# A change to a kernel

A Trainium2 kernel in raw Bass. Each change is traced through the code before it is run; then its result is given, and at the end why.

## The inputs

From the reference program:

~~~python
D_MODEL = 1024
BATCH = 1
SEQ = 2048
DEPTH = 1
N_META = 16
RWKV_WIDTH = D_MODEL // 2
HEAD_DIM = 64
RWKV_HEADS = RWKV_WIDTH // HEAD_DIM
W_LORA = 64
A_LORA = 64
G_LORA = 128
RWKV_PROJ = 3 * RWKV_WIDTH + W_LORA + A_LORA + G_LORA
RWKV_SPLITS = [RWKV_WIDTH, 2 * RWKV_WIDTH, 3 * RWKV_WIDTH, 3 * RWKV_WIDTH + W_LORA, 3 * RWKV_WIDTH + W_LORA + A_LORA]
GN_EPS = 64e-5
S5_WIDTH = D_MODEL // 2
S5_GROUP = 16
S5_GROUPS = S5_WIDTH // S5_GROUP
S5_STATE = 64
N_BRANCH = 2
PROJ_WIDTH = RWKV_PROJ + S5_WIDTH + N_BRANCH * D_MODEL
D_FF = 2816
CONV_W = 3
RMS_EPS = 1e-6
kernel_name = "rwkv7_s5_gated_hybrid_block"
~~~

The reference program's inputs, by name, type and shape:

~~~text
x: float32 [1, 2048, 1024]
meta_tokens: float32 [16, 1024]
norm_mix_pre: float32 [1, 1024]
norm_mix_post: float32 [1, 1024]
w_in: float32 [1, 1024, 4352]
rwkv_shift_mu: float32 [1, 1792]
rwkv_w0: float32 [1, 512]
rwkv_w_up: float32 [1, 64, 512]
rwkv_a0: float32 [1, 512]
rwkv_a_up: float32 [1, 64, 512]
rwkv_g_up: float32 [1, 128, 512]
rwkv_k_k: float32 [1, 512]
rwkv_k_a: float32 [1, 512]
rwkv_r_k: float32 [1, 8, 64]
rwkv_ln_gain: float32 [1, 512]
rwkv_ln_bias: float32 [1, 512]
rwkv_w_branch: float32 [1, 512, 1024]
s5_lambda_re: float32 [1, 32, 64]
s5_lambda_im: float32 [1, 32, 64]
s5_log_dt: float32 [1, 32]
s5_b_re: float32 [1, 32, 64, 16]
s5_b_im: float32 [1, 32, 64, 16]
s5_c_re: float32 [1, 32, 16, 64]
s5_c_im: float32 [1, 32, 16, 64]
s5_d: float32 [1, 512]
s5_w_glu: float32 [1, 512, 2048]
w_out: float32 [1, 1024, 1024]
norm_ffn_pre: float32 [1, 1024]
norm_ffn_post: float32 [1, 1024]
ffn_w_up: float32 [1, 1024, 5632]
ffn_conv_w: float32 [1, 3, 2816]
ffn_conv_b: float32 [1, 2816]
ffn_w_down: float32 [1, 2816, 1024]
~~~

## The kernel

This version passes the check below. Parts that the changes do not touch are left out, as marked.

~~~python
import math
from contextlib import ExitStack
import concourse.bass as bass
from concourse import mybir
F32 = mybir.dt.float32
F32R = mybir.dt.float32r
BF16 = mybir.dt.bfloat16
ALU = mybir.AluOpType
ACT = mybir.ActivationFunctionType
P = 128
D_MODEL, SEQ, N_META = 1024, 2048, 16
T = N_META + SEQ
KD = D_MODEL // P
SLOTS = 2
RMS_EPS, GN_EPS = 1e-6, 64e-5
RWKV_WIDTH, HEAD_DIM = D_MODEL // 2, 64
PAIRS = RWKV_WIDTH // P
RWKV_PROJ = 3 * RWKV_WIDTH + 256
CHUNK = 64
CHUNKS = -(-T // CHUNK)
ROLE_A, ROLE_B, ROLE_K, ROLE_R, ROLE_V = range(5)
S5_GROUPS, S5_GROUP, S5_STATE = 32, 16, 64
S5_CHUNK = P // S5_GROUP
# ... lines 24 to 30 stand in the diff
N_BLOCKS = 6
N_TOK = T // N_BLOCKS
COLUMNS = (("mu", M_RWKV), ("w0", PAIRS), ("a0", PAIRS), ("k_k", PAIRS), ("k_a", PAIRS), ("r_k", PAIRS), ("ln_g", PAIRS),
           ("ln_b", PAIRS), ("mix_pre", KD), ("ffn_pre", KD), ("conv_w", CONV_W * M_FF), ("conv_b", M_FF))
COL = {name: sum(n for _, n in COLUMNS[:j]) for j, (name, _) in enumerate(COLUMNS)}
N_COLS = sum(n for _, n in COLUMNS)
ROUNDER = 1.5 * 2.0 ** 23
def two_pi_parts():
    parts, rest = [], 2 * math.pi
    for bits in (8, 10):
        unit = 2.0 ** (math.floor(math.log2(rest)) - bits + 1)
        parts.append(math.floor(rest / unit) * unit)
        rest -= parts[-1]
    return parts + [rest]
TWO_PI_PARTS = two_pi_parts()
def norm_transpose(nc, name, sems, psum, src, x_hi, x_lo, gain, ident):
    rows_loaded, squares_done, std_ready, rstd_ready, rows_normed, turned, gained_ready, hi_ready, lo_ready, \
        eps_ready = sems(name, [("rows_loaded", 2), "squares_done", "std_ready", "rstd_ready", "rows_normed",
                                "turned", "gained_ready", "hi_ready", "lo_ready", "eps_ready"])
    with ExitStack() as ctx:
        sb = lambda n, shape, dt: ctx.enter_context(nc.sbuf_tensor(f"{name}_{n}", shape, dt))
        rows = sb("rows", [NT_ROWS, SLOTS, D_MODEL], F32)
        normed = sb("normed", [NT_ROWS, SLOTS, D_MODEL], F32)
        squares = sb("squares", [NT_ROWS, SLOTS, D_MODEL], BF16)
        stat = sb("stat", [NT_ROWS, SLOTS, 3], F32)
        eps = sb("eps", [NT_ROWS, 1], F32)
        gained = sb("gained", [P, SLOTS, KD, NT_ROWS], F32)
        block = ctx.enter_context(nc.Block())
        PAIRS_OF_TILES = T // NT_ROWS // SLOTS
        def turned_ps(u):
            return psum[:, 2 * u:2 * u + 2, 0:4 * NT_ROWS].rearrange("p b (k t) -> p b k t", k=4)
        LAST = PAIRS_OF_TILES - 1
# ... lines 63 to 74 left out
        def _(sp):
            with sp.Fori(0, PAIRS_OF_TILES) as i:
                for u in range(SLOTS):
                    sp.wait_ge(rows_normed, 2 * i + u + 1)
                    sp.dma_start(rows[:, u, :], src[bass.ds((2 * i + u) * NT_ROWS, NT_ROWS), :]).then_inc(rows_loaded[u], 16)
        @block.scalar
        def _(act):
            nc.scalar.preload_act_table(ACT.Sqrt)
            act.wait_ge(eps_ready, 1)
            def statistics(s, u, i):
                act.wait_ge(rows_loaded[u], 16 * i + 16)
                act.wait_ge(rows_normed, s + 1)
                nc.scalar.activation(squares[:, u, :], rows[:, u, :], ACT.Square, accum_out=stat[:, u, 0:1]).then_inc(squares_done, 1)
                act.wait_ge(squares_done, s + 1)
                nc.scalar.activation(stat[:, u, 1:2], stat[:, u, 0:1], ACT.Sqrt, scale=1.0 / D_MODEL, bias=eps[:]).then_inc(std_ready, 1)
            def split(s, u, i):
                act.wait_ge(gained_ready, s + 1 + SLOTS)
                nc.scalar.activation(x_hi[:, :, bass.ds(s * NT_ROWS, NT_ROWS)], gained[:, u], ACT.Copy).then_inc(hi_ready, 1)
            tiles(act, statistics, split)
        @block.vector
        def _(dve):
# ... lines 96 to 99 left out
            def norm(s, u, i):
# ... lines 101 to 103 left out
                dve.wait_ge(turned, s + 1)
                nc.vector.tensor_scalar(normed[:, u, :], rows[:, u, :], stat[:, u, 2:3], None, ALU.mult).then_inc(rows_normed, 1)
            def split(s, u, i):
                dve.wait_ge(turned, s + 1 + SLOTS)
                dve.wait_ge(lo_ready, s + 1)
                nc.vector.tensor_tensor(gained[:, u].rearrange("p (b k) t -> p b k t", b=2), turned_ps(u),
                                        gain.rearrange("p (b k) -> p b k", b=2).unsqueeze(3).broadcast_to([P, 2, 4, NT_ROWS]), ALU.mult).then_inc(gained_ready, 1)
                dve.wait_ge(hi_ready, s + 1)
                nc.vector.tensor_tensor(x_lo[:, :, bass.ds(s * NT_ROWS, NT_ROWS)], gained[:, u],
                                        x_hi[:, :, bass.ds(s * NT_ROWS, NT_ROWS)].bitcast(F32), ALU.subtract).then_inc(lo_ready, 1)
            tiles(dve, norm, split)
        @block.tensor
        def _(pe):
            pe.sem_inc(turned, SLOTS)
            with pe.Fori(0, PAIRS_OF_TILES) as i:
                for u in range(SLOTS):
                    pe.wait_ge(rows_normed, 2 * i + u + 1 + SLOTS)
                    pe.wait_ge(gained_ready, 2 * i + u + 1)
                    for k in range(KD):
# ... lines 123 to 132 stand in the diff
        w_hi = sb("w_hi", [P, SLOTS, KD, P], F32R)
        w_lo = sb("w_lo", [P, SLOTS, KD, P], F32R)
# ... lines 135 to 166 stand in the diff
                        store(2 * i - 2 + u, u)
            for u in range(SLOTS):
                store_gate(2 * LAST + u, u)
            for u in range(SLOTS):
                sp.wait_ge(stored[u], 16 * (M_RWKV + M_GATE) // 2 + 16)
# ... lines 172 to 178 stand in the diff
                    pe.wait_ge(evacuated, m * N_BLOCKS + n + 1)
                    cols = slice(n * N_TOK, (n + 1) * N_TOK)
                    for k in range(KD):
                        for w, x in ((w_hi, x_hi), (w_hi, x_lo), (w_lo, x_hi)):
                            mm = nc.tensor.matmul(psum[:, n, 0:N_TOK], w[:, u, k, :], x[:, k, cols],
                                                  start=(k == 0 and w is w_hi and x is x_hi), stop=(k == KD - 1 and w is w_lo))
                    mm.then_inc(products_done, 1)
            tile_loop(pe, tile)
        @block.scalar
        def _(act):
            act.sem_inc(evacuated, N_BLOCKS)
            act.wait_ge(pad_ready, 1)
            def split(m, i, u):
                if u == 0 and isinstance(i, int) and i > LAST:
                    return
                act.wait_ge(weight_loaded[u], 16 * i + 16)
# ... lines 195 to 209 stand in the diff
            tile_loop(act, tile)
        @block.vector
        def _(dve):
            nc.vector.memset(pre[:, :, 0:2], 0.0).then_inc(pad_ready, 1)
            dve.sem_inc(split_lo, SLOTS)
            dve.sem_inc(mixed_ready, SLOTS)
            def split(m, i, u):
                if u == 0 and isinstance(i, int) and i > LAST:
                    return
                dve.wait_ge(weight_loaded[u], 16 * i + 16)
# ... lines 220 to 322 stand in the diff
    def __call__(self, instruction):
        instruction.then_inc(self.sem, 1)
        self.n += 1
def s5_scan(nc, name, sems, psum, params, u_in, y_out, ident):
    G, H, C, N = S5_GROUPS, S5_GROUP, S5_CHUNK, S5_CHUNKS
    HG = G // 2
    J = C + 1
    names = ["params_loaded", "act_small", "small_ready", "u_loaded", "tables_built", "e_turned", "e_ready", "kernel_done",
             "kernel_ready", "toeplitz_loaded", "toeplitz_ready", "zeroed", "injected", "inject_used", "state_ready",
             "y_done", "y_ready", "y_turned", "y_flat", "stored", "dve_done", "factors_ready", "pool_done", "out_built"]
    (params_loaded, act_small, small_ready, u_loaded, tables_built, e_turned, e_ready, kernel_done,
     kernel_ready, toeplitz_loaded, toeplitz_ready, zeroed, injected, inject_used, state_ready,
     y_done, y_ready, y_turned, y_flat, stored, dve_done, factors_ready, pool_done, out_built) = sems(name, names)
    with ExitStack() as ctx:
        sb = lambda n, shape, dt=F32: ctx.enter_context(nc.sbuf_tensor(f"{name}_{n}", shape, dt))
# ... lines 338 to 373 left out
        block = ctx.enter_context(nc.Block())
# ... lines 375 to 380 left out
        def _(sp):
            for tile, key in ((lam_re, "lam_re"), (lam_im, "lam_im"), (log_dt, "log_dt"), (skip, "skip"),
                              (b_re, "b_re"), (b_im, "b_im"), (c_re, "c_re"), (c_im, "c_im")):
                sp.dma_start(tile[:], params[key]).then_inc(params_loaded, 16)
            for half in range(2):
                sp.wait_ge(y_done, half * HG)
                sp.dma_start(u[:], u_in[:, half * HG:(half + 1) * HG, :]).then_inc(u_loaded, 16)
                sp.wait_ge(kernel_ready, half + 1)
                sp.wait_ge(zeroed, 1)
                for tau in range(C):
                    sp.dma_start(toeplitz[tau * H:(tau + 1) * H, :, tau * H:], kernel_t[:, :, 0:P - tau * H]).then_inc(toeplitz_loaded, 16)
                for kt in range(2):
                    sp.wait_ge(y_flat, 6 * (2 * half + kt + 1))
                    sp.dma_start(y_out[2 * half + kt], y_cols[:, kt, :]).then_inc(stored, 16)
            sp.wait_ge(stored, 64)
        @block.gpsimd
        def _(pool):
# ... lines 398 to 400 left out
            for half in range(2):
# ... lines 402 to 412 left out
                nc.gpsimd.tensor_tensor(in_2[:], in_2[:], in_tmp[:], ALU.subtract).then_inc(tables_built, 1)
                pool.wait_ge(tables_built, half + 1)
        @block.scalar
        def _(act):
# ... lines 417 to 424 left out
            for half in range(2):
                for j in range(2):
                    act.wait_ge(e_turned, 2 * half + j + 1)
                    nc.scalar.activation(in_t[:, j].rearrange("p (b g) c -> p b (g c)", b=4), psum[:, 4 * j:4 * j + 4, :], ACT.Copy).then_inc(e_ready, 1)
# ... lines 429 to 434 left out
                for kt in range(2):
                    for ct in range(CT):
                        for th in range(2):
# ... lines 438 to 441 left out
                            first = ct * NT_ROWS * C + th * 4
                            dst = y_cols[:, kt, ct * NT_ROWS * C:(ct + 1) * NT_ROWS * C].rearrange("p (c a) -> p a c", a=C)[:, 4 * th:4 * th + 4, :]
                            nc.scalar.activation(dst, psum[:, 6 + e % 2, 0:4 * NT_ROWS].rearrange("p (a c) -> p a c", a=4), ACT.Copy).then_inc(y_flat, 1)
        @block.vector
        def _(dve):
# ... lines 447 to 556 left out
            for half in range(2):
# ... lines 558 to 593 left out
                for g in range(HG):
                    last = nc.vector.scalar_tensor_tensor(toeplitz[:, g, :], ident, skip[:, half * HG + g:half * HG + g + 1], toeplitz[:, g, :], ALU.mult, ALU.add)
# ... lines 596 to 673 left out
def rwkv_prepare(nc, name, sems, psum, proj, lora, cols, prep, bonus_out, gate_out, chunk_decay):
# ... lines 675 to 692 left out
    WIDE = SPAN[0]
    with ExitStack() as ctx:
        sb = lambda n, shape, dt=F32: ctx.enter_context(nc.sbuf_tensor(f"{name}_{n}", shape, dt))
# ... lines 696 to 698 left out
        sig, a, cs, cs_prev, kk, work, bonus, gate = (sb(n, [P, 2, WIDE]) for n in
# ... lines 700 to 705 left out
        block = ctx.enter_context(nc.Block())
        col = lambda key, j: cols[:, COL[key] + j:COL[key] + j + 1]
        def units(first=0, last=UNITS):
# ... lines 709 to 716 left out
        def _(sp):
            tokens = lambda h: slice(START[h], START[h] + SPAN[h])
            def load(s, j, h, n):
                if s >= RKV_SLOTS:
                    sp.wait_ge(bonus_ready, s - RKV_SLOTS + 1)
                sp.dma_start(rkv[:, s % RKV_SLOTS, :, 0:n], proj[j:3 * PAIRS:PAIRS, :, tokens(h)].rearrange("a p t -> p a t")).then_inc(loaded[s % RKV_SLOTS], 16)
# ... lines 723 to 878 left out
def rwkv_chunks(nc, name, sems, psum, prep, v_dram, chunk_decay, masks_dram, bonus_dram, gate_dram, cols, y_out, ident):
# ... lines 880 to 888 left out
    with ExitStack() as ctx:
        sb = lambda n, shape, dt=F32: ctx.enter_context(nc.sbuf_tensor(f"{name}_{n}", shape, dt))
# ... lines 891 to 909 left out
        block = ctx.enter_context(nc.Block())
# ... lines 911 to 932 left out
        def _(sp):
            sp.dma_start(masks[:], masks_dram).then_inc(masks_loaded, 16)
            def load(r, v, t0, n, sem):
                for h in range(2):
                    rows = slice(h * 64, (h + 1) * 64)
                    src = (prep[r] if r < 4 else v_dram)[:, rows, bass.ds(t0, n)]
                    sp.dma_start(roles[rows, v, r, :, h, S - n:S], src.rearrange("j p t -> p j t")).then_inc(sem[v], 16)
# ... lines 940 to 1198 left out
        def _(act):
# ... lines 1200 to 1216 left out
            def u_out(c):
# ... lines 1218 to 1220 left out
            def y_out_of(c):
                at(act, y_done, 1, c, 1)
                done(act, normed, 2, c)
                for h in range(2):
                    rows = slice(h * 64, (h + 1) * 64)
# ... lines 1226 to 1232 left out
            def y_flat_out(c):
                at(act, y_turned, 1, c, 2)
                for h in range(2):
                    rows = slice(h * 64, (h + 1) * 64)
# ... lines 1237 to 1275 left out
def branch_mix(nc, name, sems, psum, ya_dram, yb_dram, w_tiles, gates, mix_out):
    act_loaded, act_split_hi, act_split_lo, weight_loaded, split_hi, split_lo, products_done, sig_ready, mul_done, \
        za_used, mixed_ready, gates_loaded, stored = sems(name, [
            ("act_loaded", 2), "act_split_hi", "act_split_lo", "weight_loaded", "split_hi", "split_lo", "products_done",
            "sig_ready", "mul_done", "za_used", "mixed_ready", ("gates_loaded", 2), ("stored", 2)])
    with ExitStack() as ctx:
        sb = lambda n, shape, dt: ctx.enter_context(nc.sbuf_tensor(f"{name}_{n}", shape, dt))
        y_hi = sb("y_hi", [P, 2, K4, T], F32R)
        y_lo = sb("y_lo", [P, 2, K4, T], F32R)
        weight = sb("weight", [P, 3, K4, P], F32)
        w_hi = sb("w_hi", [P, SLOTS, 3, K4, P], F32R)
        w_lo = sb("w_lo", [P, SLOTS, 3, K4, P], F32R)
        sig = sb("sig", [P, SLOTS, N_TOK], F32)
        term = sb("term", [P, SLOTS, N_TOK], F32)
        gate = sb("gate", [P, 2, T], F32)
        mixed = sb("mixed", [P, SLOTS, T], F32)
        raw_a = sb("raw_a", [P, K4, N_TOK], F32)
        raw = (mixed[:, 1, 0:K4 * N_TOK].rearrange("p (k t) -> p k t", k=K4), raw_a[:])
        block = ctx.enter_context(nc.Block())
        LAST = KD // 2 - 1
        def tile_loop(eng, body, first=0):
            with eng.Fori(first, LAST) as i:
                for u in range(SLOTS):
                    body(2 * i + u, i, u)
            for u in range(SLOTS):
                body(2 * LAST + u, LAST, u)
# ... lines 1302 to 1304 left out
        def _(sp):
# ... lines 1306 to 1312 left out
            def load_gates(m, h):
                cols = slice(h * (T // 2), (h + 1) * (T // 2))
# ... lines 1315 to 1320 left out
            def store(m, u):
# ... lines 1322 to 1345 left out
        def _(pe):
            pe.sem_inc(products_done, SLOTS * 3 * N_BLOCKS)
            def tile(m, i, u):
                pe.wait_ge(split_hi, m + 1)
                pe.wait_ge(split_lo, m + 1)
                for n in range(N_BLOCKS):
                    for j in range(3):
# ... lines 1353 to 1361 left out
                        for k in range(K4):
                            src = 0 if part == 0 else 1
                            cols = slice(n * N_TOK, (n + 1) * N_TOK)
# ... lines 1365 to 1370 left out
        def _(act):
            act.sem_inc(sig_ready, SLOTS)
            def split(m, u):
                if isinstance(m, int) and m >= KD:
                    return
                act.wait_ge(weight_loaded, 16 * m + 16)
                act.wait_ge(products_done, (m + 1) * 3 * N_BLOCKS)
                nc.scalar.activation(w_hi[:, u], weight[:], ACT.Copy).then_inc(split_hi, 1)
# ... lines 1379 to 1384 left out
            def tile(m, i, u):
                split(m + 1, 1 - u)
                for n in range(N_BLOCKS):
                    if isinstance(m, int) and m == 0 and n + 1 < N_BLOCKS:
                        split_activations(n + 1)
                    act.wait_ge(products_done, ((m + SLOTS) * N_BLOCKS + n) * 3 + 1)
                    act.wait_ge(za_used, m * N_BLOCKS + n + 1)
                    nc.scalar.activation(sig[:, n % 2, :], psum[:, bank(n, 0), 0:N_TOK], ACT.Sigmoid).then_inc(sig_ready, 1)
# ... lines 1393 to 1396 left out
        def _(dve):
# ... lines 1398 to 1400 left out
            def split(m, u):
                if isinstance(m, int) and m >= KD:
                    return
                dve.wait_ge(split_hi, m + 1)
                nc.vector.tensor_tensor(w_lo[:, u], weight[:], w_hi[:, u].bitcast(F32), ALU.subtract).then_inc(split_lo, 1)
            split(0, 0)
            def split_activations(n):
                for b in range(2):
                    cols = slice(n * N_TOK, (n + 1) * N_TOK)
# ... lines 1410 to 1412 left out
            def tile(m, i, u):
                split(m + 1, 1 - u)
                dve.wait_ge(stored[u], 16 * i + 16)
                for n in range(N_BLOCKS):
                    cols = slice(n * N_TOK, (n + 1) * N_TOK)
# ... lines 1418 to 1433 left out
def token_projection(nc, name, sems, psum, acts, first_col, w_dram, k_tiles, passes, gain, residual, out, out_first, meta_tile, next_norm=None):
    TILES = SEQ // P
    LAST = TILES // 2 - 1
# ... lines 1437 to 1440 left out
        squares_done, std_ready, rstd_ready, scaled, finished, stored, gain_loaded, eps_ready = sems(name, [
            ("weight_loaded", RAW), "w_hi_done", "w_lo_done", "k_done", "acts_loaded", "acts_hi", "acts_lo",
            "evacuated", ("rows_loaded", 2), "summed", "squares_done", "std_ready", "rstd_ready", "scaled", "finished",
            ("stored", 2), "gain_loaded", "eps_ready"])
    row_squares_done, row_std_ready, row_rstd_ready, row_normed, turned, turned_out = sems(name + "_next", [
        "row_squares_done", "row_std_ready", "row_rstd_ready", "row_normed", "turned", "turned_out"])
    with ExitStack() as ctx:
        sb = lambda n, shape, dt: ctx.enter_context(nc.sbuf_tensor(f"{name}_{n}", shape, dt))
        w_hi = sb("w_hi", [P, k_tiles, D_MODEL], F32R)
        w_lo = sb("w_lo", [P, k_tiles, D_MODEL], F32R)
# ... lines 1451 to 1454 left out
        rows = sb("rows", [P, SLOTS, D_MODEL], F32)
# ... lines 1456 to 1460 left out
        if next_norm:
            next_x, next_gain, ident = next_norm
# ... lines 1463 to 1465 left out
        block = ctx.enter_context(nc.Block())
        def tiles(eng, ahead, body, part, first=0):
# ... lines 1468 to 1491 left out
        def _(sp):
# ... lines 1493 to 1501 left out
            def store(r, u, n, token):
# ... lines 1503 to 1539 left out
        def _(pe):
            pe.sem_inc(k_done, k_tiles)
            for part in range(passes):
                def products(s, r, u, i, n, token):
                    pe.wait_ge(acts_hi, s + 1)
                    pe.wait_ge(acts_lo, s + 2)
                    pe.wait_ge(evacuated, s + 1)
                    for k in range(k_tiles):
                        pe.wait_ge(w_lo_done, part * k_tiles + k + 1)
                        for h in range(2):
                            for a, w in ((a_hi, w_hi), (a_hi, w_lo), (a_lo, w_hi)):
                                mm = nc.tensor.matmul(psum[0:n, 2 * u + h, :], a[:, u, k, 0:n], w[:, k, h * HALF:(h + 1) * HALF],
                                                      start=(k == 0 and a is a_hi and w is w_hi), stop=(k == k_tiles - 1 and a is a_lo))
                        mm.then_inc(k_done, 1)
                def turn(s, r, u, i, n, token):
                    pe.wait_ge(row_normed, r + 1 + SLOTS)
                    pe.wait_ge(turned_out, r + 1)
                    for k in range(KD):
                        mm = nc.tensor.transpose(psum[:, 4 + 2 * u + k // 4, k % 4 * P:k % 4 * P + n], row_normed_buf[0:n, u, k * P:(k + 1) * P], ident[0:n, 0:n])
                    mm.then_inc(turned, 1)
# ... lines 1560 to 1566 left out
        def _(act):
# ... lines 1568 to 1571 left out
            for part in range(passes):
                def split(s, r, u, i, n, token):
                    act.wait_ge(acts_loaded, 16 * s + 16)
                    act.wait_ge(k_done, s * k_tiles if not isinstance(s, int) or s > 1 else k_tiles)
                    nc.scalar.activation(a_hi[:, u, :, 0:n], a_raw[:, :, 0:n], ACT.Copy).then_inc(acts_hi, 1)
# ... lines 1577 to 1609 left out
        def _(dve):
# ... lines 1611 to 1617 left out
            for part in range(passes):
                def split(s, r, u, i, n, token):
                    dve.wait_ge(acts_hi, s + 1)
                    nc.vector.tensor_tensor(a_lo[:, u, :, 0:n], a_raw[:, :, 0:n], a_hi[:, u, :, 0:n].bitcast(F32), ALU.subtract).then_inc(acts_lo, 1)
# ... lines 1622 to 1665 left out
def ffn_up(nc, name, sems, psum, x, x_hi, x_lo, w_tiles, conv_w, conv_b, hidden_out):
    weight_loaded, split_hi, split_lo, products_done, a_evacuated, conv_done, gelu_done, b_used, tap_done, stored = sems(name, [
        "weight_loaded", "split_hi", "split_lo", "products_done", "a_evacuated", "conv_done", "gelu_done", "b_used", "tap_done", ("stored", 2)])
    x_split_hi, x_split_lo = sems(name + "_x", ["x_split_hi", "x_split_lo"])
    with ExitStack() as ctx:
        sb = lambda n, shape, dt: ctx.enter_context(nc.sbuf_tensor(f"{name}_{n}", shape, dt))
        weight = sb("weight", [P, 2, KD, P], F32)
        w_hi = sb("w_hi", [P, SLOTS, 2, KD, P], F32R)
        w_lo = sb("w_lo", [P, SLOTS, 2, KD, P], F32R)
        a_pre = sb("a_pre", [P, T], F32)
        hidden = sb("hidden", [P, SLOTS, SEQ], F32)
        block = ctx.enter_context(nc.Block())
        GROUPS = 2 * N_BLOCKS
        LAST = M_FF // 2 - 1
        def tile_loop(eng, body):
            with eng.Fori(0, LAST) as i:
                for u in range(SLOTS):
                    body(2 * i + u, i, u)
            for u in range(SLOTS):
                body(2 * LAST + u, LAST, u)
# ... lines 1686 to 1689 left out
        def _(sp):
            def load(m):
                sp.wait_ge(split_lo, m + 1)
                sp.dma_start(weight[:], w_tiles[bass.ds(m, 1)].rearrange("o p a k c -> p (o a k) c")).then_inc(weight_loaded, 16)
            def store(m, u):
                sp.wait_ge(b_used, m * N_BLOCKS + 2 * N_BLOCKS)
                sp.dma_start(hidden_out[bass.ds(m, 1)].rearrange("o p t -> p (o t)"), hidden[:, u, :]).then_inc(stored[u], 16)
            for u in range(SLOTS):
                sp.sem_inc(stored[u], 16)
            for u in range(SLOTS):
                load(u)
            with sp.Fori(1, M_FF // 2) as i:
                for u in range(SLOTS):
                    load(2 * i + u)
                    store(2 * i - 2 + u, u)
            for u in range(SLOTS):
                store(2 * LAST + u, u)
            for u in range(SLOTS):
                sp.wait_ge(stored[u], 16 * M_FF // 2 + 16)
        @block.tensor
        def _(pe):
            pe.sem_inc(products_done, SLOTS * GROUPS)
            def tile(m, i, u):
                pe.wait_ge(split_hi, m + 1)
                pe.wait_ge(split_lo, m + 2)
                for part in range(2):
                    for n in range(N_BLOCKS):
# ... lines 1717 to 1731 left out
                        mm.then_inc(products_done, 1)
            tile_loop(pe, tile)
        @block.scalar
        def _(act):
            act.sem_inc(a_evacuated, N_BLOCKS)
            def split(m, i, u):
                if isinstance(i, int) and i > LAST:
                    return
                act.wait_ge(weight_loaded, 16 * m + 16)
                act.wait_ge(products_done, (m + 1) * GROUPS)
                nc.scalar.activation(w_hi[:, u], weight[:], ACT.Copy).then_inc(split_hi, 1)
            def split_x(n):
                nc.scalar.activation(x_hi[:, :, block_cols(n)], x[:, :, block_cols(n)], ACT.Copy).then_inc(x_split_hi, 1)
# ... lines 1745 to 1748 left out
            def tile(m, i, u):
                split(m + 1, i + u, 1 - u)
                act.wait_ge(conv_done, m + 1)
                for n in range(N_BLOCKS):
                    act.wait_ge(products_done, (m + SLOTS) * GROUPS + n + 1)
                    nc.scalar.activation(a_pre[:, n * N_TOK:(n + 1) * N_TOK], psum[:, bank(u, 0, n), 0:N_TOK], ACT.Copy).then_inc(a_evacuated, 1)
                act.wait_ge(conv_done, m + 2)
                nc.scalar.activation(hidden[:, u, :], hidden[:, u, :], ACT.Gelu_apprx_tanh).then_inc(gelu_done, 1)
            tile_loop(act, tile)
        @block.vector
        def _(dve):
            dve.sem_inc(split_lo, 1)
            dve.sem_inc(conv_done, 1)
            dve.sem_inc(b_used, N_BLOCKS)
            def split(m, i, u):
                if isinstance(i, int) and i > LAST:
                    return
                dve.wait_ge(split_hi, m + 1)
                nc.vector.tensor_tensor(w_lo[:, u], weight[:], w_hi[:, u].bitcast(F32), ALU.subtract).then_inc(split_lo, 1)
            def split_x(n):
                dve.wait_ge(x_split_hi, n + 1)
                nc.vector.tensor_tensor(x_lo[:, :, block_cols(n)], x[:, :, block_cols(n)], x_hi[:, :, block_cols(n)].bitcast(F32), ALU.subtract).then_inc(x_split_lo, 1)
# ... lines 1771 to 1774 left out
            def tile(m, i, u):
# ... lines 1776 to 1781 left out
                nc.vector.tensor_scalar(out, tap(2), weight_of(2), conv_b[:, bass.ds(m, 1)], ALU.mult, ALU.add).then_inc(tap_done, 1)
# ... lines 1783 to 1787 left out
                for n in range(N_BLOCKS):
                    skip = N_META if n == 0 else 0
                    cols = hidden[:, u, n * N_TOK - N_META + skip:(n + 1) * N_TOK - N_META]
                    dve.wait_ge(products_done, (m + SLOTS) * GROUPS + N_BLOCKS + n + 1)
                    nc.vector.tensor_tensor(cols, cols, psum[:, bank(u, 1, n), skip:N_TOK], ALU.mult).then_inc(b_used, 1)
            tile_loop(dve, tile)
def hybrid_block(nc, ins, out):
    dram = lambda name, shape: nc.dram_tensor("scratch_" + name, shape, F32).ap()
    rwkv_proj = dram("rwkv_proj", [M_RWKV, P, T])
    gates = dram("gates", [M_GATE, P, T])
    s5_u = dram("s5_u", [P, S5_GROUPS, S5_CHUNKS])
    roles = dram("roles", [4, PAIRS, P, T])
    bonus = dram("bonus", [PAIRS, P, T])
    rwkv_gate = dram("rwkv_gate", [PAIRS, P, T])
    rwkv_y = dram("rwkv_y", [K4, P, T])
    s5_y = dram("s5_y", [K4, P, T])
    mixed = dram("mixed", [KD, P, T])
    h1 = dram("h1", [T, D_MODEL])
    hidden = dram("hidden", [M_FF, P, SEQ])
    with ExitStack() as ctx:
        in_use = []
        def sems(prefix, names):
            def new(n):
                in_use.append(nc.alloc_semaphore(f"{prefix}_{n}"))
                return in_use[-1]
            return [new(n) if isinstance(n, str) else [new(f"{n[0]}{j}") for j in range(n[1])] for n in names]
# ... lines 1814 to 1817 left out
        psum = ctx.enter_context(nc.psum_tensor("psum", [P, 8, 512], F32))
        cols_t = ctx.enter_context(nc.sbuf_tensor("cols_sb", [P, N_COLS], F32))
        ident_t = ctx.enter_context(nc.sbuf_tensor("ident_sb", [P, P], F32))
        decay_t = ctx.enter_context(nc.sbuf_tensor("chunk_decay", [P, PAIRS, CHUNKS], F32))
        cols, ident, decay = cols_t[:], ident_t[:], decay_t[:]
        consts_loaded, = sems("main", ["consts_loaded"])
        with nc.Block() as block:
            @block.sync
            def _(sp):
                sp.dma_start(cols, ins["columns"]).then_inc(consts_loaded, 16)
                sp.dma_start(ident, ins["identity"]).then_inc(consts_loaded, 16)
                sp.wait_ge(consts_loaded, 32)
        def normed_part(name, stack):
            return stack.enter_context(nc.sbuf_tensor(name, [P, KD, T], F32R))
# ... lines 1832 to 1839 stand in the diff
        stage_ends()
        s5_scan(nc, "s5", sems, psum, ins, s5_u, s5_y, ident)
        branch_mix(nc, "mix", sems, psum, rwkv_y, s5_y, ins["w_mix_tiles"], gates, mixed)
        with ExitStack() as inner:
            h_normed = inner.enter_context(nc.sbuf_tensor("h_normed", [P, KD, T], F32))[:]
            token_projection(nc, "mixout", sems, psum, mixed, N_META, ins["w_out"], KD, 1, ins["mix_post"], ins["h0"], h1, N_META, True,
                             (h_normed, cols[:, COL["ffn_pre"]:COL["ffn_pre"] + KD], ident))
            stage_ends()
        with ExitStack() as inner:
            h_lo, h_hi = normed_part("h_lo", inner), normed_part("h_hi", inner)
            ffn_up(nc, "up", sems, psum, h_normed, h_hi, h_lo, ins["w_up_tiles"], cols[:, COL["conv_w"]:COL["conv_w"] + CONV_W * M_FF],
                   cols[:, COL["conv_b"]:COL["conv_b"] + M_FF], hidden)
        token_projection(nc, "down", sems, psum, hidden, 0, ins["w_down"], M_FF // 2, 2, ins["ffn_post"], h1, out, 0, False)
        stage_ends()
def lay_out(np, i):
    i = {name: np.asarray(a) for name, a in i.items()}
    one = {name: a[0] for name, a in i.items() if name != "meta_tokens"}
    channels = lambda a: a.reshape(-1, P).T
    def k_tiles(w, width):
        k, m = w.shape
        return w.reshape(k // P, P, m // width, width).transpose(2, 1, 0, 3)
    columns = {"mu": "rwkv_shift_mu", "w0": "rwkv_w0", "a0": "rwkv_a0", "k_k": "rwkv_k_k", "k_a": "rwkv_k_a", "r_k": "rwkv_r_k",
               "ln_g": "rwkv_ln_gain", "ln_b": "rwkv_ln_bias", "mix_pre": "norm_mix_pre", "ffn_pre": "norm_ffn_pre",
               "conv_w": "ffn_conv_w", "conv_b": "ffn_conv_b"}
    w_in = one["w_in"]
    s5_at = RWKV_PROJ
    gates_at = s5_at + D_MODEL // 2
    glu, up = one["s5_w_glu"], one["ffn_w_up"]
    twice = lambda a: np.concatenate([a, a], axis=0)
    rows = lambda a: np.broadcast_to(a[None], (P, *a.shape))
    index = np.arange(P)
    head, token = index // CHUNK, index % CHUNK
    same = head[:, None] == head[None, :]
    r, c = token[:, None], token[None, :]
    masks = [same & (r < c), same & (r <= c), same & (c == r + 1) & (r % 2 == 0)]
    masks += [same & (r // b % 2 == 1) & (c // b == r // b - 1) for b in (2, 4, 8, 16, 32)]
    arrays = {
        "h0": np.concatenate([i["meta_tokens"], one["x"]], axis=0),
# ... lines 1878 to 1885 stand in the diff
        "mix_post": rows(one["norm_mix_post"]),
        "w_up_tiles": np.stack([k_tiles(up[:, :D_FF], P), k_tiles(up[:, D_FF:], P)], axis=2),
        "w_down": one["ffn_w_down"].reshape(M_FF, P, D_MODEL),
        "ffn_post": rows(one["norm_ffn_post"]),
        "lam_re": twice(one["s5_lambda_re"].T),
        "lam_im": twice(one["s5_lambda_im"].T),
        "log_dt": rows(one["s5_log_dt"]),
        "skip": np.tile(one["s5_d"].reshape(S5_GROUPS, S5_GROUP).T, (S5_CHUNK, 1)),
        "b_re": twice(one["s5_b_re"].transpose(1, 0, 2)),
        "b_im": twice(one["s5_b_im"].transpose(1, 0, 2)),
        "c_re": twice(one["s5_c_re"].transpose(2, 0, 1)),
        "c_im": twice(one["s5_c_im"].transpose(2, 0, 1)),
    }
    return {name: np.ascontiguousarray(a) for name, a in arrays.items()}
def kernel(**inputs):
    import numpy as np
    import concourse.bacc as bacc
    from concourse.bass_utils import run_bass_kernel_spmd
    arrays = lay_out(np, inputs)
    nc = bacc.Bacc("TRN2", target_bir_lowering=False, num_devices=1)
    ins = {name: nc.dram_tensor(f"in_{name}", a.shape, F32, kind="ExternalInput").ap() for name, a in arrays.items()}
    out = nc.dram_tensor("out_h", [SEQ, D_MODEL], F32, kind="ExternalOutput").ap()
    hybrid_block(nc, ins, out)
    r = run_bass_kernel_spmd(nc, [{f"in_{name}": a for name, a in arrays.items()}], core_ids=[0])
    return r.results[0]["out_h"].reshape(1, SEQ, D_MODEL)
~~~

## The check

Each version is built for the chip and then run in the instruction-level simulator with its race detector on. The run must end, and the outputs must be finite and agree with the reference within bounds. A version can fail by a data race, a semaphore race, a deadlock, NaN or inf, wrong values, a read of memory that it has not written, or a refusal by the build. The simulator fills memory that was never written with NaN and refuses most reads of bytes that still belong to an earlier tile.

## Change 1, to the kernel above

~~~diff
--- before.py
+++ after.py
@@ -24,7 +24,7 @@
 S5_CHUNKS = T // S5_CHUNK
 CT = 3
 NT_ROWS = S5_CHUNKS // CT
-M_RWKV, M_GATE = RWKV_PROJ // P, 2 * D_MODEL // P
+M_RWKV, M_GATE, M_S5 = RWKV_PROJ // P, 2 * D_MODEL // P, D_MODEL // 2 // P
 D_FF, CONV_W = 2816, 3
 M_FF = D_FF // P
 K4 = RWKV_WIDTH // P
@@ -123,10 +123,10 @@
                         mm = nc.tensor.transpose(turned_ps(u)[:, k // 4, k % 4, :], normed[:, u, k * P:(k + 1) * P],
                                                  ident[0:NT_ROWS, 0:NT_ROWS])
                     mm.then_inc(turned, 1)
-def in_projection(nc, name, sems, psum, x_hi, x_lo, w_tiles, mu, rwkv_out, gate_out):
-    weight_loaded, split_hi, split_lo, products_done, evacuated, difference_ready, mixed_ready, stored, pad_ready = sems(name, [
+def in_projection(nc, name, sems, psum, x_hi, x_lo, w_tiles, mu, s5_out, rwkv_out, gate_out):
+    weight_loaded, split_hi, split_lo, products_done, evacuated, difference_ready, mixed_ready, stored, pad_ready, s5_stored = sems(name, [
         ("weight_loaded", 2), "split_hi", "split_lo", "products_done", "evacuated", "difference_ready", "mixed_ready",
-        ("stored", 2), "pad_ready"])
+        ("stored", 2), "pad_ready", ("s5_stored", 2)])
     with ExitStack() as ctx:
         sb = lambda n, shape, dt: ctx.enter_context(nc.sbuf_tensor(f"{name}_{n}", shape, dt))
         weight = sb("weight", [P, SLOTS, KD, P], F32)
@@ -135,32 +135,50 @@
         pre = sb("pre", [P, SLOTS, 2 + T], F32)
         mixed = sb("mixed", [P, SLOTS, T], F32)
         block = ctx.enter_context(nc.Block())
-        LAST = (M_RWKV + M_GATE) // 2 - 1
-        def tile_loop(eng, body):
-            with eng.Fori(0, M_RWKV // 2) as i:
+        TILES = M_S5 + M_RWKV + M_GATE
+        LAST = TILES // 2 - 1
+        S5_END, RWKV_END = M_S5 // 2, (M_S5 + M_RWKV) // 2
+        N_CHUNKS = N_TOK // S5_CHUNK
+        def tile_loop(eng, body, after_s5=None):
+            for i in range(S5_END):
                 for u in range(SLOTS):
-                    body(2 * i + u, i, u, True)
-            with eng.Fori(M_RWKV // 2, LAST) as i:
+                    body(2 * i + u, i, u, "s5")
+            if after_s5:
+                after_s5()
+            with eng.Fori(S5_END, RWKV_END) as i:
                 for u in range(SLOTS):
-                    body(2 * i + u, i, u, False)
+                    body(2 * i + u, i, u, "rwkv")
+            with eng.Fori(RWKV_END, LAST) as i:
+                for u in range(SLOTS):
+                    body(2 * i + u, i, u, "gate")
             for u in range(SLOTS):
-                body(2 * LAST + u, LAST, u, False)
+                body(2 * LAST + u, LAST, u, "gate")
         @block.sync
         def _(sp):
             def load(m, u):
                 sp.wait_ge(split_lo, m + 1)
                 sp.dma_start(weight[:, u], w_tiles[bass.ds(m, 1)].rearrange("o p k c -> p (o k) c")).then_inc(weight_loaded[u], 16)
+            def store_s5(m, u):
+                sp.wait_ge(evacuated, m * N_BLOCKS + 2 * N_BLOCKS)
+                groups = P // S5_GROUP
+                for a in range(S5_CHUNK):
+                    dst = s5_out[a * S5_GROUP:(a + 1) * S5_GROUP, m * groups:(m + 1) * groups, :].rearrange("h g c -> g h c")
+                    sp.dma_start(dst, mixed[:, u, a * S5_CHUNKS:(a + 1) * S5_CHUNKS]).then_inc(s5_stored[u], 16)
             def store_rwkv(m, u):
-                sp.wait_ge(mixed_ready, m + 1 + SLOTS)
-                sp.dma_start(rwkv_out[bass.ds(m, 1)].rearrange("o p t -> p (o t)"), mixed[:, u, :]).then_inc(stored[u], 16)
+                sp.wait_ge(mixed_ready, m + 1 + SLOTS - M_S5)
+                sp.dma_start(rwkv_out[bass.ds(m - M_S5, 1)].rearrange("o p t -> p (o t)"), mixed[:, u, :]).then_inc(stored[u], 16)
             def store_gate(m, u):
                 sp.wait_ge(evacuated, m * N_BLOCKS + 2 * N_BLOCKS)
-                sp.dma_start(gate_out[bass.ds(m - M_RWKV, 1)].rearrange("o p t -> p (o t)"), mixed[:, u, :]).then_inc(stored[u], 16)
+                sp.dma_start(gate_out[bass.ds(m - M_S5 - M_RWKV, 1)].rearrange("o p t -> p (o t)"), mixed[:, u, :]).then_inc(stored[u], 16)
             for u in range(SLOTS):
                 sp.sem_inc(stored[u], 16)
             for u in range(SLOTS):
                 load(u, u)
-            for first, last, store in ((1, M_RWKV // 2 + 1, store_rwkv), (M_RWKV // 2 + 1, LAST + 1, store_gate)):
+            for i in range(1, S5_END + 1):
+                for u in range(SLOTS):
+                    load(2 * i + u, u)
+                    store_s5(2 * i - 2 + u, u)
+            for first, last, store in ((S5_END + 1, RWKV_END + 1, store_rwkv), (RWKV_END + 1, LAST + 1, store_gate)):
                 with sp.Fori(first, last) as i:
                     for u in range(SLOTS):
                         load(2 * i + u, u)
@@ -172,7 +190,7 @@
         @block.tensor
         def _(pe):
             pe.sem_inc(products_done, SLOTS * N_BLOCKS)
-            def tile(m, i, u, rwkv):
+            def tile(m, i, u, kind):
                 pe.wait_ge(split_hi, m + 1)
                 pe.wait_ge(split_lo, m + 1 + SLOTS)
                 for n in range(N_BLOCKS):
@@ -195,15 +213,21 @@
                 act.wait_ge(products_done, (m + 1) * N_BLOCKS)
                 nc.scalar.activation(w_hi[:, u], weight[:, u], ACT.Copy).then_inc(split_hi, 1)
             split(0, 0, 0)
-            def tile(m, i, u, rwkv):
+            def tile(m, i, u, kind):
                 split(m + 1, i + u, 1 - u)
-                if rwkv:
-                    act.wait_ge(mixed_ready, m + 1)
+                if kind == "s5":
+                    if i:
+                        act.wait_ge(s5_stored[u], 16 * S5_CHUNK * i)
+                elif kind == "rwkv":
+                    act.wait_ge(mixed_ready, m + 1 - M_S5)
                 else:
-                    act.wait_ge(stored[u], 16 * i + 16)
+                    act.wait_ge(stored[u], 16 * (i - S5_END) + 16)
                 for n in range(N_BLOCKS):
                     act.wait_ge(products_done, (m + SLOTS) * N_BLOCKS + n + 1)
-                    if rwkv:
+                    if kind == "s5":
+                        by_place = mixed[:, u, :].rearrange("p (a c) -> p c a", a=S5_CHUNK)[:, n * N_CHUNKS:(n + 1) * N_CHUNKS, :]
+                        nc.scalar.activation(by_place, psum[:, n, 0:N_TOK].rearrange("p (c a) -> p c a", a=S5_CHUNK), ACT.Copy).then_inc(evacuated, 1)
+                    elif kind == "rwkv":
                         nc.scalar.activation(pre[:, u, 2 + n * N_TOK:2 + (n + 1) * N_TOK], psum[:, n, 0:N_TOK], ACT.Copy).then_inc(evacuated, 1)
                     else:
                         nc.scalar.activation(mixed[:, u, n * N_TOK:(n + 1) * N_TOK], psum[:, n, 0:N_TOK], ACT.Sigmoid).then_inc(evacuated, 1)
@@ -220,103 +244,20 @@
                 dve.wait_ge(split_hi, m + 1)
                 nc.vector.tensor_tensor(w_lo[:, u], weight[:, u], w_hi[:, u].bitcast(F32), ALU.subtract).then_inc(split_lo, 1)
             split(0, 0, 0)
-            def tile(m, i, u, rwkv):
+            def tile(m, i, u, kind):
                 split(m + 1, i + u, 1 - u)
-                if not rwkv:
+                if kind != "rwkv":
                     return
                 dve.wait_ge(evacuated, (m + 2) * N_BLOCKS)
-                dve.wait_ge(stored[u], 16 * i + 16)
+                dve.wait_ge(stored[u], 16 * (i - S5_END) + 16)
                 nc.vector.tensor_tensor(mixed[:, u, :], pre[:, u, 1:1 + T], pre[:, u, 2:2 + T], ALU.subtract).then_inc(difference_ready, 1)
-                dve.wait_ge(difference_ready, m + 1)
-                nc.vector.scalar_tensor_tensor(mixed[:, u, :], mixed[:, u, :], mu[:, bass.ds(m, 1)], pre[:, u, 2:2 + T],
+                dve.wait_ge(difference_ready, m + 1 - M_S5)
+                nc.vector.scalar_tensor_tensor(mixed[:, u, :], mixed[:, u, :], mu[:, bass.ds(m - M_S5, 1)], pre[:, u, 2:2 + T],
                                                ALU.mult, ALU.add).then_inc(mixed_ready, 1)
-            tile_loop(dve, tile)
-def s5_inputs(nc, name, sems, psum, x_hi, x_lo, w_dram, u_out, ident):
-    HG = S5_GROUPS // 2
-    COLS = HG * S5_GROUP
-    weight_loaded, split_hi, split_lo, products_done, evacuated, turned, turned_out, stored = sems(name, [
-        "weight_loaded", "split_hi", "split_lo", "products_done", "evacuated", "turned", "turned_out", "stored"])
-    with ExitStack() as ctx:
-        sb = lambda n, shape, dt: ctx.enter_context(nc.sbuf_tensor(f"{name}_{n}", shape, dt))
-        weight = sb("weight", [P, KD, COLS], F32)
-        w_hi = sb("w_hi", [P, 2, KD, COLS], F32R)
-        w_lo = sb("w_lo", [P, 2, KD, COLS], F32R)
-        rows = sb("rows", [NT_ROWS, SLOTS, HG, S5_CHUNK, S5_GROUP], F32)
-        cols = sb("cols", [P, HG, NT_ROWS], F32)
-        block = ctx.enter_context(nc.Block())
-        @block.sync
-        def _(sp):
-            sp.sem_inc(stored, 16)
-            for half in range(2):
-                sp.wait_ge(split_lo, half + 1)
-                sp.dma_start(weight[:], w_dram[half]).then_inc(weight_loaded, 16)
-            for half in range(2):
-                for ct in range(CT):
-                    sp.wait_ge(turned_out, half * CT + (ct + 2))
-                    sp.dma_start(u_out[:, half * HG:(half + 1) * HG, ct * NT_ROWS:(ct + 1) * NT_ROWS], cols[:]).then_inc(stored, 16)
-            sp.wait_ge(stored, 16 * 2 * CT + 16)
-        @block.tensor
-        def _(pe):
-            pe.sem_inc(products_done, 1)
-            pe.sem_inc(turned, 1)
-            for half in range(2):
-                def products(ct):
-                    for tau in range(S5_CHUNK):
-                        pe.wait_ge(evacuated, half * (CT * S5_CHUNK) + (ct * S5_CHUNK + tau + 1))
-                        first = ct * NT_ROWS * S5_CHUNK + tau
-                        for k in range(KD):
-                            for x, w in ((x_hi, w_hi), (x_hi, w_lo), (x_lo, w_hi)):
-                                mm = nc.tensor.matmul(psum[0:NT_ROWS, tau % 4, 0:COLS], x[:, k, first:first + (NT_ROWS - 1) * S5_CHUNK + 1:S5_CHUNK], w[:, half, k, :],
-                                                      start=(k == 0 and x is x_hi and w is w_hi), stop=(k == KD - 1 and x is x_lo))
-                        mm.then_inc(products_done, 1)
-                def turn(ct):
-                    pe.wait_ge(evacuated, half * (CT * S5_CHUNK) + ((ct + 1) * S5_CHUNK + 4))
-                    pe.wait_ge(turned_out, half * CT + (ct + 1))
-                    for g in range(HG):
-                        mm = nc.tensor.transpose(psum[:, 4 + g // 4, (g % 4) * NT_ROWS:(g % 4 + 1) * NT_ROWS],
-                                                 rows[:, ct % 2, g].rearrange("c t h -> c (t h)"), ident[0:NT_ROWS, 0:NT_ROWS])
-                    mm.then_inc(turned, 1)
-                pe.wait_ge(split_hi, half + 1)
-                pe.wait_ge(split_lo, half + 2)
-                products(0)
-                for ct in range(1, CT):
-                    products(ct)
-                    turn(ct - 1)
-                turn(CT - 1)
-        @block.scalar
-        def _(act):
-            act.sem_inc(evacuated, 4)
-            def split(half):
-                act.wait_ge(weight_loaded, 16 * half + 16)
-                nc.scalar.activation(w_hi[:, half], weight[:], ACT.Copy).then_inc(split_hi, 1)
-            split(0)
-            for half in range(2):
-                for ct in range(CT):
-                    if half == 0 and ct == 1:
-                        split(1)
-                    if ct >= 2:
-                        act.wait_ge(turned, half * CT + ct)
-                    else:
-                        act.wait_ge(turned, half * CT + 1)
-                    for tau in range(S5_CHUNK):
-                        act.wait_ge(products_done, half * (CT * S5_CHUNK) + (ct * S5_CHUNK + tau + 2))
-                        nc.scalar.activation(rows[:, ct % 2, :, tau, :], psum[0:NT_ROWS, tau % 4, 0:COLS].rearrange("c (g h) -> c g h", h=S5_GROUP),
-                                             ACT.Copy).then_inc(evacuated, 1)
-        @block.vector
-        def _(dve):
-            dve.sem_inc(split_lo, 1)
-            dve.sem_inc(turned_out, 1)
-            def split(half):
-                dve.wait_ge(split_hi, half + 1)
-                nc.vector.tensor_tensor(w_lo[:, half], weight[:], w_hi[:, half].bitcast(F32), ALU.subtract).then_inc(split_lo, 1)
-            split(0)
-            for half in range(2):
-                for ct in range(CT):
-                    if half == 0 and ct == 1:
-                        split(1)
-                    dve.wait_ge(turned, half * CT + (ct + 2))
-                    dve.wait_ge(stored, half * (16 * CT) + (16 * ct + 16))
-                    nc.vector.tensor_copy(cols[:].rearrange("p (b g) c -> p b (g c)", b=4), psum[:, 4:8, 0:4 * NT_ROWS]).then_inc(turned_out, 1)
+            def s5_tiles_stored():
+                for u in range(SLOTS):
+                    dve.wait_ge(s5_stored[u], 16 * S5_CHUNK * S5_END)
+            tile_loop(dve, tile, s5_tiles_stored)
 class Count:
     def __init__(self, sem):
         self.sem, self.n = sem, 0
@@ -1832,8 +1773,7 @@
         with ExitStack() as inner:
             x_hi, x_lo = normed_part("x_hi", inner), normed_part("x_lo", inner)
             norm_transpose(nc, "pre", sems, psum, ins["h0"], x_hi, x_lo, cols[:, COL["mix_pre"]:COL["mix_pre"] + KD], ident)
-            in_projection(nc, "proj", sems, psum, x_hi, x_lo, ins["w_in_tiles"], cols[:, COL["mu"]:COL["mu"] + M_RWKV], rwkv_proj, gates)
-            s5_inputs(nc, "s5in", sems, psum, x_hi, x_lo, ins["w_in_s5"], s5_u, ident)
+            in_projection(nc, "proj", sems, psum, x_hi, x_lo, ins["w_in_tiles"], cols[:, COL["mu"]:COL["mu"] + M_RWKV], s5_u, rwkv_proj, gates)
         stage_ends()
         rwkv_prepare(nc, "prep", sems, psum, rwkv_proj, ins["lora"], cols, roles, bonus, rwkv_gate, decay)
         rwkv_chunks(nc, "chunk", sems, psum, roles, rwkv_proj[2 * PAIRS:3 * PAIRS], decay, ins["chunk_masks"], bonus, rwkv_gate, cols, rwkv_y, ident)
@@ -1878,8 +1818,7 @@
         "columns": np.concatenate([channels(one[columns[name]]) for name, _ in COLUMNS], axis=1),
         "identity": np.eye(P, dtype=np.float32),
         "chunk_masks": np.stack(masks, axis=1).astype(np.float32),
-        "w_in_tiles": np.concatenate([k_tiles(w_in[:, :s5_at], P), k_tiles(w_in[:, gates_at:], P)], axis=0),
-        "w_in_s5": k_tiles(w_in[:, s5_at:gates_at], S5_GROUPS * S5_GROUP // 2),
+        "w_in_tiles": np.concatenate([k_tiles(w, P) for w in (w_in[:, s5_at:gates_at], w_in[:, :s5_at], w_in[:, gates_at:])], axis=0),
         "lora": np.stack([np.concatenate([one["rwkv_w_up"], one["rwkv_a_up"]], axis=0), one["rwkv_g_up"]], axis=1),
         "w_mix_tiles": np.stack([k_tiles(w, P) for w in (one["rwkv_w_branch"], glu[:, :D_MODEL], glu[:, D_MODEL:])], axis=2),
         "w_out": one["w_out"].reshape(KD, P, D_MODEL),
~~~

### Trace

1. Hunks in order.
- Constants: adds `M_S5` = 512 // 128 = 4, beside `M_RWKV` = 14 and `M_GATE` = 16.
- `in_projection` signature and semaphores: adds `s5_out` and the pair `s5_stored`.
- Loop shape and SP: `TILES` = 34, `LAST` = 16, `S5_END` = 2, `RWKV_END` = 9, `N_CHUNKS` = 344 // 8 = 43. Adds `store_s5`, and shifts `store_rwkv` and `store_gate`.
- PE: only the parameter name changes.
- ACT: an "s5" branch writes `mixed` in place order, and other counts shift.
- DVE: counts and the `mu` index shift, `s5_tiles_stored` is added, and `s5_inputs` is removed with all its semaphores.
- Call site: `s5_u` goes into `in_projection`.
- Inputs: `w_in_tiles` is ordered s5, rwkv, gate. `w_in_s5` is gone.

2. Tile coverage. `tile_loop` gives s5 m = 0..3 as Python integers, rwkv i = 2..8 so m = 4..17, gate i = 9..15 so m = 18..31, then m = 32, 33. SP loads 0, 1, then 2..5 statically, 6..19 in `Fori(3, 10)`, and 20..33 in `Fori(10, 17)`. Its stores trail by two: 0..3, 4..17, 18..31, 32..33. Both sides name the same kind for each m. The last `split(34, 17, 0)` returns by `i > LAST`.

3. Does the weight ring still turn in the static part? `split_lo` starts at 2. `load(2, 0)` needs 3, met by DVE `split(0)`; `load(4, 0)` needs 5, met by `split(2)` in DVE's tile 1. ACT `split(2, 1, 0)` waits `weight_loaded[0]` ≥ 32 and `products_done` ≥ 18, which is 12 plus tile 0's six. `split(4, 2, 0)` waits 48, from loads 0, 2 and 4. PE at tile 3 waits `split_lo` ≥ 6 and finds 2 + 4. No count is out of step.

4. PSUM banks. PE waits `evacuated` ≥ 6m + n + 1 with 6 preset. For m = 1, n = 0 that is 7, so tile 0's bank 0 has been read. The s5 branch increments `evacuated` once per n, as the other kinds do, and ACT reads bank n only after `(m + SLOTS) * N_BLOCKS + n + 1` products. TensorE write and ScalarE read of a bank therefore alternate by completed instructions.

5. Could `store_s5` read `mixed` early, or ACT overwrite it early? SP waits `evacuated` ≥ 6m + 12: for m = 0 that is 12 = 6 + 6, all six blocks. The eight DMAs bring `s5_stored[0]` to 128. ACT's tile 2 (i = 1) waits `16 * S5_CHUNK * i` = 128 before writing slot 0. Tile 2's DMAs cannot be issued before tile 2 is evacuated, so no later increment can fill in for a slow one. The Trainium skill's DMA page warns of exactly that sharing; here the 128 is exactly the sum of all DMAs issued so far.

6. Handover of `mixed` from s5 to rwkv. At m = 4 DVE's `stored[0]` wait is 16 * 0 + 16 = 16, already preset, so it protects nothing. What keeps DVE from writing over tile 2's store? `tile_loop(dve, tile, s5_tiles_stored)` runs before the rwkv loop and waits both `s5_stored[u]` ≥ 256 = 2 tiles × 8 × 16. That orders the DMA reads, and through them ACT's writes, ahead of the subtraction. ACT itself writes `pre` in the rwkv kind, so it needs no such wait.

7. Is that DVE wait a cycle? `s5_stored[1]` = 256 needs `store_s5(3, 1)`, which needs `evacuated` ≥ 30, so ACT tile 3. ACT tile 3 first does `split(4)`, needing load 4 (step 3) and `products_done` ≥ 30 = 12 + tiles 0..2. PE tile 3 needs splits through 3. SP must pass `load(5, 1)`, needing `split_lo` ≥ 6, from DVE `split(3)` in tile 2. DVE issues `split(4)` in tile 3 before stopping at the wait. Nothing in the chain needs DVE beyond there.

8. Rwkv counts. `mixed_ready` starts at 2. ACT at m = 4 waits 1, at m = 6 waits 3, met after DVE finishes tile 4, which frees `pre` slot 0. SP at m = 4 waits 4 + 1 + 2 − 4 = 3, tile 4's result. `difference_ready` at m = 4 waits 1, at m = 17 waits 14. DVE at i = 3 waits `stored[0]` ≥ 32, tile 4's store. `evacuated` keeps absolute m: (4 + 2) × 6 = 36 = 6 + 30. `mu` and `rwkv_out` indices run 0..13.

9. Gate counts. ACT at i = 9 waits 16 × 7 + 16 = 128 = preset 16 plus seven rwkv stores. At i = 16 it waits 240, fourteen stores plus 16. `gate_out` index is m − 18, so 0..15. The final SP wait is 16 × 30 // 2 + 16 = 256 = 16 + 15 stores. That wait omits `s5_stored`, but DVE held both at 256, and both are complete before the block ends.

10. Layout of s5 data. `psum` block n holds tokens n·344 onward; "p (c a)" with a = 8 gives chunk 43n + c and place a. Destination `mixed[:, u, :]` viewed "p (a c) -> p c a" is [128, 258, 8], sliced 43 chunks; 6 × 43 = 258, so every one of 2064 elements is written before the store. Both operands have shape [128, 43, 8], fp32, partition in dim 0, legal for ScalarE.

11. The new DMA. Destination: `s5_out[16a:16a+16, 8m:8m+8, :]` turned to [8, 16, 258]; source: [128, 258]. Do the unequal shapes fail? `ffn_up` loads `weight[:]`, shape [128, 2, 8, 128], from "p (o a k) c", shape [128, 16, 128], in a version that builds, so shape identity is not required there. Here the elements number 33024 on each side and the last dimension, 258, agrees. The extra dimension is on the DRAM side, so the SBUF partition step stays in dim 0, which the DMA page requires. Partition p = 16g + h matches walking g outer, h inner.

12. Does the consumer see the same values? The old path put `(t h)` on partitions, group, chunk. The new one writes row 16a + h, group 8m + g, chunk c. Column 128m + 16g + h of the s5 weights is group 8m + g, member h. `k_tiles(w, P)` on columns 1792..2303 gives four tiles in that order. All 128 × 32 × 258 elements of `s5_u` are written. The three products (hi·hi, hi·lo, lo·hi) are retained; start falls on the first and stop on the last.

13. Ordering to `s5_scan`. Its load of `u_in` is in a later block after `stage_ends()`, and DVE has waited for full completion. The body of `stage_ends` is left out, but no s5 increment is outstanding by then. Space falls, since `s5_inputs` is gone and no buffer is added. Its waits all used its own semaphores, none left behind in printed code.

14. Weighing. Every count closes. The riskiest new access is DVE's rwkv write into `mixed` after the s5 stores, closed by `dve.wait_ge(s5_stored[u], 16 * S5_CHUNK * S5_END)`. The residual doubt is the builder's acceptance of the [8, 16, 258] against [128, 258] DMA. The forecast is a pass.

Verdict before the run: it passes the check (chance of passing: 88 in 100).

### Result

The version passed the check. It also gave the right result on a Trainium2 chip.

## Why change 1 passed

A near version failed with a semaphore race:

~~~text
SemaphoreRace: Pool (I-2479) clears semaphore 123:proj_s5_stored0 from 256 to 0 but is not ordered after these increments of it, which may then land after it:
  SP (I-338) (incremented it to 144)
  SP (I-339) (incremented it to 160)
  SP (I-340) (incremented it to 176)
  SP (I-341) (incremented it to 192)
  SP (I-342) (incremented it to 208)
  SP (I-343) (incremented it to 224)
  SP (I-344) (incremented it to 240)
  SP (I-345) (incremented it to 256)
~~~

From that version to this one:

~~~diff
--- before.py
+++ after.py
@@ -140,8 +140,10 @@
         S5_END, RWKV_END = M_S5 // 2, (M_S5 + M_RWKV) // 2
         N_CHUNKS = N_TOK // S5_CHUNK
-        def tile_loop(eng, body):
+        def tile_loop(eng, body, after_s5=None):
             for i in range(S5_END):
                 for u in range(SLOTS):
                     body(2 * i + u, i, u, "s5")
+            if after_s5:
+                after_s5()
             with eng.Fori(S5_END, RWKV_END) as i:
                 for u in range(SLOTS):
@@ -248,6 +250,4 @@
                     return
                 dve.wait_ge(evacuated, (m + 2) * N_BLOCKS)
-                if isinstance(i, int) and i == S5_END:
-                    dve.wait_ge(s5_stored[u], 16 * S5_CHUNK * S5_END)
                 dve.wait_ge(stored[u], 16 * (i - S5_END) + 16)
                 nc.vector.tensor_tensor(mixed[:, u, :], pre[:, u, 1:1 + T], pre[:, u, 2:2 + T], ALU.subtract).then_inc(difference_ready, 1)
@@ -255,5 +255,8 @@
                 nc.vector.scalar_tensor_tensor(mixed[:, u, :], mixed[:, u, :], mu[:, bass.ds(m - M_S5, 1)], pre[:, u, 2:2 + T],
                                                ALU.mult, ALU.add).then_inc(mixed_ready, 1)
-            tile_loop(dve, tile)
+            def s5_tiles_stored():
+                for u in range(SLOTS):
+                    dve.wait_ge(s5_stored[u], 16 * S5_CHUNK * S5_END)
+            tile_loop(dve, tile, s5_tiles_stored)
 class Count:
     def __init__(self, sem):
~~~

The easiest break is the handover from the S5 tiles to the RWKV tiles. `stored[0]` is preset to 16, so DVE's first wait at i = 2, `16 * (i - S5_END) + 16` = 16, holds nothing. The final SP wait covers `stored`, not `s5_stored`. `tile_loop` calls `after_s5()` between the unrolled S5 part and the first `Fori`, so DVE waits for 256 on both semaphores: 2 tiles × 8 DMAs × 16.

The near version put that wait under `isinstance(i, int) and i == S5_END`. In the "rwkv" kind `i` is the `Fori` value, so the wait was never emitted. ACT's `16 * S5_CHUNK * i` covers the first 128 at i = 1. The message lists exactly the next eight increments, 144 to 256, as unordered with Pool's clear.

The deciding rule, from the message: a clear must be ordered after every earlier increment of its semaphore. The DMA page adds that only the full count means the data landed.

The trace in hindsight. Steps 6 and 9 decided it: the last SP wait omits `s5_stored` while DVE holds both at 256. Step 9 thereby closes the near version's fault. Recounted: 12 and 30 for `evacuated`, 128 and 256 for `s5_stored`, 36 at m = 4, 128 and 240 for ACT's gate waits, 33024 elements on each side of the DMA. Step 13 rests partly on the unseen body of `stage_ends`. Step 11 inferred from the `ffn_up` load that the builder takes unequal DMA shapes; the pass settles that doubt, and the chip run confirms the values.

To carry over. When a new per-stage DMA semaphore is added to a loop split into unrolled and `Fori` parts, check that an emitted wait reaches its full final count before the buffer's next writer and before the clear; an `isinstance(i, int)` guard on the index of a `Fori` of several trips, as here, emits nothing.
